# A change to a kernel

A Trainium2 kernel in Tile. Each change is traced through the code before it is run; then its result is given, and at the end why.

## The inputs

From the reference program:

~~~python
D_MODEL = 1024
BATCH = 1
SEQ = 256
DEPTH = 2
N_MIXERS = 2
N_SB_LAYERS = (DEPTH + 1) // 2
N_MLA_LAYERS = DEPTH // 2
Q_BLOCK = 128
EPS = 1e-6
SB_HEADS = 16
SB_HEAD_DIM = D_MODEL // SB_HEADS
MLA_HEADS = 16
MLA_Q_LORA = 256
MLA_KV_LORA = 128
MLA_NOPE_DIM = 64
MLA_ROPE_DIM = 32
MLA_V_DIM = 64
ROPE_THETA = 10000.0
D_FF = 2816
FFN_RESIDUAL_WEIGHT = 0.5
N_NORMS_PER_LAYER = 6
N_A_LAYERS = DEPTH // 2
N_B_LAYERS = DEPTH - N_A_LAYERS
PLE_DIM = 256
NORM_EPS = 1e-6
GATED_NORM_EPS = 1e-5
SSM_EXPAND = 2
D_INNER = SSM_EXPAND * D_MODEL
SSM_HEADDIM = 64
SSM_HEADS = D_INNER // SSM_HEADDIM
SSM_GROUPS = 8
SSM_HPG = SSM_HEADS // SSM_GROUPS
SSM_STATE = 128
CONV_K = 4
CONV_DIM = D_INNER + 2 * SSM_GROUPS * SSM_STATE
D_IN_PROJ = D_INNER + CONV_DIM + SSM_HEADS
SSD_CHUNK = 128
HEAD_DIM = 64
N_Q_HEADS = D_MODEL // HEAD_DIM
N_KV_HEADS = 2
Q_PER_KV = N_Q_HEADS // N_KV_HEADS
WINDOW = 128
ROT_DIM = HEAD_DIM // 4
ROPE_THETA_2 = 500000.0
PEER_HEADS = 8
N_KEYS = 128
def setup_inputs(seed=0):
    out = dict(first_inputs(seed))
    for name, value in second_inputs(seed + 1).items():
        if name != "x":
            out[name + "_2"] = value
    return out
def setup_inputs(seed=0):
    import zlib
    import numpy as np
    out = dict(_drawn_inputs(seed))
    spreads = {}
    factors = {'ssm_conv_b_2': 3.175,
     'ssm_D_2': 2.99,
     'kv_norm_2': 5.363,
     'kv_b_2': 5.688,
     'attn_norm_2': 8.0,
     'q_b_2': 8.0,
     'sinks_2': 8.0,
     'o_b_2': 15.421,
     'ple_norm_2': 6.93}
    for name, (base, spread) in spreads.items():
        noise = np.random.default_rng([zlib.crc32(name.encode()), seed]).standard_normal(out[name].shape)
        drawn = base * np.exp(spread * noise) if base else spread * noise
        out[name] = __import__('jax').numpy.asarray(drawn.astype(out[name].dtype))
    for name, factor in factors.items():
        out[name] = (out[name] * factor).astype(out[name].dtype)
    return out
~~~

## The kernel

This version passes the check below. Parts that the changes do not touch are left out, as marked.

~~~python
import math
from contextlib import ExitStack
import numpy as np
import concourse.bass as bass
import concourse.tile as tile
from concourse import mybir
from concourse._compat import with_exitstack
F32 = mybir.dt.float32
F32R = mybir.dt.float32r
BF16 = mybir.dt.bfloat16
F16 = mybir.dt.float16
I32 = mybir.dt.int32
U32 = mybir.dt.uint32
AF = mybir.ActivationFunctionType
ALU = mybir.AluOpType
AX = mybir.AxisListType
PSUM = bass.MemoryType.PSUM
P = 128
D = 1024
KD = D // P
T = 2
S = 256
NEG = -1.0e30
VERY_NEG = -3.0e38
DFF = 2816
NCH = DFF // 256
NHB = DFF // P
GC = {}
# ... lines 29 to 36 left out
NGC = _n
ROWS = {}
# ... lines 39 to 46 left out
NROW = _n
STAIR = [16 // (a + 1) for a in range(16)]
STAIR_OFF = [sum(STAIR[:a]) for a in range(16)]
NCAND = sum(STAIR)
VFROM = 30
UTICK = 1.3
EMP = 0
EM = lambda nc, h: nc.gpsimd if EMP & 1 << h % 2 else nc.vector
MEET = lambda nc: nc.gpsimd
GW = 2.6
LO0 = 24
LO1 = 72
LOS = 2
CW = 1.0
HS0 = 1
FF = 3
MAN0 = 4
MANE = {mybir.EngineType.DVE}
ELAG = 1
HOT = "gaga"
GSCALE = 2.0 ** 15
HEAD = 4
TLAG = 1
SBLEAD = 1
MLAPOOL = (7, 8)
AHEAD = 4
OLAG = 2
SSM_ORDER = (8, 9, 10, 11, 4, 5, 6, 7, 2, 3)
LEAD = 7
LATE = 6
MLAG = 1
NLAG = 2
LENT = 4
NOT_LENDING = ("mamba", "peer0", "peer1", "final")
VAHEAD = 8
RAW = 4
CONV = 3
NA = 4
NB = 4
GA = 1
REGION = {mybir.EngineType.PE, mybir.EngineType.Activation, mybir.EngineType.DVE,
          mybir.EngineType.Pool}
class Unit:
    def __init__(self, ap, kb, cols):
        self.ap, self.kb, self.cols, self.n = ap, kb, cols, kb * cols
        self.eng = None
        self.hi = self.lo = None
class Stream:
    RAW = RAW
    CONV = CONV
# ... lines 97 to 110 left out
    def enter(self):
        self.phase += 1
        self.extra, self.lent = None, 0
    def lend(self, pool, n):
        self.extra, self.lent = pool, n
    def lend_ahead(self, places):
        self.ahead = places, self.phase + 1
    def dma(self, upto):
        while self.d < min(upto, len(self.units)):
            u = self.units[self.d]
            raw = self.k.sp.tile([P, 1024], F32, tag="raw", bufs=self.RAW, name="raw")
            self.k.nc.sync.dma_start(raw[:, : u.n], u.ap)
            self.raw[self.d] = raw
            self.d += 1
    def place(self, u):
# ... lines 126 to 133 left out
        for way in ways:
# ... lines 135 to 138 left out
            if len(live) < bufs:
                live.append(self.c)
                return pool, bufs
        return None
    def conv(self, upto):
        nc = self.k.nc
        while self.c < min(upto, len(self.units)):
# ... lines 146 to 152 left out
            if isinstance(pool, list):
                hi, lo = pool[0]
                pool.append(pool.pop(0))
            else:
                hi = pool.tile([P, 1024], F32R, tag="whi", bufs=bufs, name="whi")
                lo = pool.tile([P, 1024], F32R, tag="wlo", bufs=bufs, name="wlo")
# ... lines 159 to 164 left out
            self.c += 1
    def take(self, n=1, conv=True):
        self.i += self.held
        self.held = n
        self.conv(self.i + n + (AHEAD if conv else 0))
        assert self.c >= self.i + n
        return self.units[self.i : self.i + n]
class HT:
    def __init__(self, hi, lo, r=None):
        self.hi, self.lo, self.r = hi, lo, r
    def blk(self, k, sl):
        return self.hi[:, k, sl], self.lo[:, k, sl]
class HTs:
    def __init__(self, parts):
        self.parts = parts
    def blk(self, k, sl):
        return self.parts[k // 8].blk(k % 8, sl)
class Next:
    def __init__(self, k, gname, where="ht", late=False):
        pool = k.hp if where == "ht" else k.kvp if where == "at" else where
        where = where if where in ("ht", "at") else "hs"
        self.late = late
        self.k, self.gname = k, gname
        self.both = pool.tile([P, 2, KD, S], F32R, tag=where, name=where)
        self.hi, self.lo = self.both[:, 0], self.both[:, 1]
        rm = k.sm.tile([P, 2, T], F32, tag="r", bufs=3, name="r")
        self.r, self.ms = rm[:, 0, :], rm[:, 1, :]
        self.src = [k.x[:, t, :] for t in range(T)]
    def blk(self, k, sl):
        return self.hi[:, k, sl], self.lo[:, k, sl]
    def trans(self, t):
        k = self.k
        self.trs = [k.tr(), k.tr()]
        for b in (0, 1, 4, 5, 2, 3, 6, 7):
            k.nc.tensor.transpose(
                self.at(b), self.src[t][:, b * P : (b + 1) * P], k.ident
            )
    def at(self, b):
        j = b // 4 * 2 + b % 2
        return self.trs[b // 2 % 2][:, j * P : (j + 1) * P]
    def splits(self, t, pairs=range(4)):
        sl = slice(t * P, (t + 1) * P)
        for pr in pairs:
            for b in (2 * pr, 2 * pr + 1):
                self.k.nc.scalar.activation(self.hi[:, b, sl], self.at(b), AF.Copy,
                                            scale=self.k.gcol(self.gname, b))
            for b in (2 * pr, 2 * pr + 1):
                self.k.nc.vector.scalar_tensor_tensor(
                    self.lo[:, b, sl], self.at(b), self.k.gcol(self.gname, b),
                    self.hi[:, b, sl].bitcast(F32), ALU.mult, ALU.subtract)
    def stats(self, t, pool):
        ts = slice(t, t + 1)
        self.k.rstd(self.r[:, ts], self.k.sumsq_x(t, pool), D, 1e-6, ms=self.ms[:, ts])
class Kern:
    def __init__(self, ctx, tc, aps):
        self.ctx, self.tc, self.nc, self.a = ctx, tc, tc.nc, aps
        nc = self.nc
        self.cp = ctx.enter_context(tc.tile_pool(name="const", bufs=1))
        self.sp = ctx.enter_context(tc.tile_pool(name="stream", bufs=1))
        self.hp = ctx.enter_context(tc.tile_pool(name="ht", bufs=1))
        self.sm = ctx.enter_context(tc.tile_pool(name="small", bufs=2))
        self.ps = ctx.enter_context(tc.tile_pool(name="acc", bufs=3, space=PSUM))
        self.pt = ctx.enter_context(tc.tile_pool(name="tr", bufs=2, space=PSUM))
        self.nm = 0
        self.bg = None
        self.credit = 0.0
        self.last_act = None
        self.nx = self.region = self.spec = self.spec_next = self.kvp = None
    def consts(self):
        nc, cp = self.nc, self.cp
        self.x = cp.tile([P, T, D], F32, name="x")
        for t in range(T):
            nc.scalar.dma_start(self.x[:, t, :], self.a["x"][t * P : (t + 1) * P, :])
        self.gc = cp.tile([P, NGC], F32, name="gc")
        nc.scalar.dma_start(self.gc, self.a["gcols"])
        self.ident = cp.tile([P, P], F32, name="ident")
        nc.gpsimd.memset(self.ident, 0.0)
        nc.gpsimd.affine_select(
            out=self.ident, in_=self.ident, compare_op=ALU.not_equal, fill=1.0,
            base=0, pattern=[[-1, P]], channel_multiplier=1,
        )
        self.identb = cp.tile([P, P], BF16, name="identb")
        nc.gpsimd.tensor_copy(self.identb, self.ident)
        self.mhalf = cp.tile([P, 16], F32, name="mhalf")
        nc.gpsimd.memset(self.mhalf, -0.5)
    def tri(self, pool, name, dtype, n, keep, other, base, step, mult):
        t = pool.tile([P, n], dtype, name=name)
        self.nc.gpsimd.memset(t, keep)
        self.nc.gpsimd.affine_select(
            out=t, in_=t, compare_op=ALU.is_ge, fill=other, base=base,
            pattern=[[step, n]], channel_multiplier=mult,
        )
        return t
    def row(self, pool, name, tag=None, bufs=1):
        off, w = ROWS[name]
        t = pool.tile([P, w], F32, tag=tag or ("row_" + name), bufs=bufs, name="row_" + name)
        self.nc.scalar.dma_start(t, self.a["rows"][0:1, off : off + w].broadcast_to([P, w]))
        return t
    def gcol(self, name, i=0):
        c = GC[name] + i
        return self.gc[:, c : c + 1]
    def mm3(self, out, lh, ll, rh, rl, start, stop):
        mm = self.nc.tensor.matmul
        mm(out, lh, rh, start=start, stop=False, skip_group_check=True)
        mm(out, lh, rl, start=False, stop=False, skip_group_check=True)
        mm(out, ll, rh, start=False, stop=stop, skip_group_check=True)
    def split(self, src, shape, tag, pool, bufs=1):
        hi = pool.tile(shape, F32R, tag=tag + "h", bufs=bufs, name=tag + "h")
        lo = pool.tile(shape, F32R, tag=tag + "l", bufs=bufs, name=tag + "l")
        self.split_into(hi, lo, src)
        return hi, lo
    def split_into(self, hi, lo, src, gain=None):
        nc = self.nc
        if gain is None:
            nc.scalar.copy(hi, src)
            nc.vector.tensor_tensor(lo, src, hi.bitcast(F32), ALU.subtract)
        else:
            nc.scalar.activation(hi, src, AF.Copy, scale=gain)
            nc.vector.scalar_tensor_tensor(
                lo, src, gain, hi.bitcast(F32), ALU.mult, ALU.subtract
            )
    def rstd(self, out, ss, n, eps, mul=1.0, ms=None):
        w = 1.0 / (mul * mul)
        g = self.nc.gpsimd
        ms = out if ms is None else ms
        g.tensor_scalar(ms, ss, w / n, w * eps, ALU.mult, ALU.add)
        g.tensor_tensor(out, ms, self.mhalf[:, : out.shape[1]], ALU.pow)
    def junk(self, pool):
        if isinstance(pool, bass.AP):
            return pool
        return pool.tile([P, D], BF16, tag="junk", bufs=1, name="junk")
    def sumsq_x(self, t, pool):
        s1 = self.sm.tile([P, 1], F32, tag="s1", bufs=4, name="s1")
        self.nc.scalar.activation(self.junk(pool), self.x[:, t, :], AF.Square, accum_out=s1)
        return s1
    def begin(self, pool):
        if self.nx is None:
            gname, where = self.spec
            self.nx = Next(self, gname, where or pool, where is None)
            if not self.nx.late:
                self.nx.trans(0)
                self.nx.splits(0)
                self.nx.stats(0, pool)
        nx, self.nx = self.nx, None
        return nx
    def tail_mid(self, t, left):
        if t == 1 and left == self.when and self.nx is not None:
            self.nx.trans(0)
    def tail_step(self, t, sq, fin, pool=None):
        if t == 0:
# ... lines 315 to 318 left out
            if self.spec_next is not None and self.spec_next[1] is not None:
                self.nx = Next(self, *self.spec_next)
                self.when = 0 if self.s.held < 3 else 1
            return
        nx = self.nx
        self.tail_mid(1, 0)
        if nx is not None:
            nx.splits(0, range(3))
        sq(1)
        for h in range(2):
            fin(1, h)
        if nx is not None:
            nx.splits(0, range(3, 4))
            nx.stats(0, pool)
    def open_region(self):
        self.region = ExitStack()
        self.region.enter_context(self.tc.manual_schedule(engines=REGION))
    def close_region(self):
        if self.region is not None:
            self.region.close()
            self.region = None
    def second(self, nx, pool):
        if nx.late:
            return
        nx.trans(1)
        nx.splits(1)
    def head_done(self, nx, pool):
        nx.stats(1, pool)
        self.s.conv(self.s.i + self.s.held + AHEAD)
        self.close_region()
    def head_units(self):
        return HEAD if self.s.lent >= 4 else 3
    def tick(self, budget=1.0):
        self.credit = min(self.credit + budget, budget) if self.bg is None else self.credit + budget
        while self.bg is not None and self.credit > 0:
            try:
                self.credit -= next(self.bg) or 1.0
            except StopIteration:
                self.bg = None
                self.credit = 0.0
    def drain_bg(self):
        while self.bg is not None:
            self.tick()
        self.credit = 0.0
    def chunk_n(self, acc, ht, units, kb0, nk, t, cols):
        k = kb0
        for u in units:
            for kk in range(u.kb):
                sl = slice(t * P, (t + 1) * P)
                self.mm3(
                    acc[:, t, :cols], ht.hi[:, k, sl], ht.lo[:, k, sl],
                    u.hi[:, kk, :], u.lo[:, kk, :], k == 0, k == nk - 1,
                )
                k += 1
    def nat(self, acc, ht, cols, head=None, mid=None, tick=0):
        i = 0
        while i < 4:
            at_head = head is not None and i == 0
            n = self.head_units() if at_head else 1
            us = self.s.take(n, conv=not at_head)
            for t in range(T):
                for j, u in enumerate(us):
                    if at_head and t == 0 and j == n - 1:
                        self.second(ht, head)
                    self.chunk_n(acc, ht, [u], 2 * (i + j), KD, t, cols)
            if at_head:
                self.head_done(ht, head)
            i += n
            self.tick(tick * n)
            if mid is not None and i in mid:
                mid[i]()
    def wide(self, accs, ht, nk, head=None, mid=None, tail=None):
        k = 0
        while k < nk:
            at_head = head is not None and k == 0
            end = min(max(self.s.lent, 3), 4)
            at_tail = tail is not None and k == nk - end
            n = end if at_tail else self.head_units() if at_head else 1
            us = self.s.take(n, conv=not at_head)
            if at_tail:
                assert self.bg is None
                self.open_region()
            for t in range(T):
                for j, u in enumerate(us):
                    if at_head and t == 0 and j == n - 1:
                        self.second(ht, head)
                    if at_tail:
                        self.tail_mid(t, n - j)
                    for h in range(2):
                        sl = slice(t * P, (t + 1) * P)
                        hs = slice(h * 512, (h + 1) * 512)
                        self.mm3(
                            accs[t][:, h, :], *ht.blk(k + j, sl),
                            u.hi[:, 0, hs], u.lo[:, 0, hs], k + j == 0, k + j == nk - 1,
                        )
                if at_tail:
                    self.tail_step(t, *tail)
            if at_head:
                self.head_done(ht, head)
            k += n
            if mid is not None and k in mid:
                mid[k]()
            self.tick(n)
    def chunk_t(self, acc, ht, nk, kb0, units):
        k = kb0
        for u in units:
            for kk in range(u.kb):
                for b in range(u.cols // P):
                    self.mm3t(acc[:, b // 2, (b % 2) * S : (b % 2 + 1) * S], u, kk, b, ht, k, nk)
                k += 1
    def mm3t(self, out, u, kk, b, ht, k, nk):
        mm = self.nc.tensor.matmul
        wh, wl = u.hi[:, kk, b * P : (b + 1) * P], u.lo[:, kk, b * P : (b + 1) * P]
        first, last = k == 0 and b % 2 == 0, k == nk - 1
        mm(out, wh, ht.hi[:, k, :], start=first, stop=False, skip_group_check=True)
        mm(out, wh, ht.lo[:, k, :], start=False, stop=False, skip_group_check=True)
        mm(out, wl, ht.hi[:, k, :], start=False, stop=last, skip_group_check=True)
    def log_exp_table(self):
        with ExitStack() as es:
            if self.last_act is not None:
                es.enter_context(self.tc.issue_after(self.last_act))
            self.nc.scalar.preload_act_table_set("natural_log_exp_and_others")
            return self.traced()
    def traced(self):
        return self.nc.cur_bb.bb.instructions[-1]
    def acc(self):
        return self.ps.tile([P, 2, 512], F32, tag="acc", name="acc")
    def tr(self):
        return self.pt.tile([P, 512], F32, tag="tr", name="tr")
    def post_norm(self, accs, grow, pool, mul):
        nc = self.nc
        r, tmp = {}, {}
        def sq(t):
            s1 = self.sm.tile([P, 1], F32, tag="s1", bufs=4, name="s1")
            nc.scalar.activation(
                self.junk(pool).rearrange("p (h c) -> p h c", h=2), accs[t], AF.Square, accum_out=s1
            )
            r[t] = self.sm.tile([P, 1], F32, tag="rp", bufs=4, name="rp")
            self.rstd(r[t], s1, D, 1e-6, mul)
            for h in range(2):
                hs = slice(h * 512, (h + 1) * 512)
                tmp[t, h] = pool.tile([P, 512], F32, tag="ptmp", bufs=3, name="ptmp")
                nc.vector.tensor_tensor(tmp[t, h], accs[t][:, h, :], grow[:, hs], ALU.mult)
        def fin(t, h):
            xt = self.x[:, t, h * 512 : (h + 1) * 512]
            nc.vector.scalar_tensor_tensor(xt, tmp[t, h], r[t], xt, ALU.mult, ALU.add)
        return sq, fin, pool
    def add_x(self, accs, pool):
        def fin(t, h):
            xt = self.x[:, t, h * 512 : (h + 1) * 512]
            self.nc.vector.tensor_tensor(xt, xt, accs[t][:, h, :], ALU.add)
        return (lambda t: None), fin, pool
    def chunk_units(self, name, n, cols=512, kb=2):
        a = self.a[name]
        return [Unit(a[i], kb, cols) for i in range(n)]
    def wide_units(self, ap, nk):
        return [Unit(ap[k * P : (k + 1) * P, :], 1, 1024) for k in range(nk)]
    def ffn_units(self, l, w):
        a = self.a["ffn_in"]
        u = [Unit(a[l, w, i], 2, 512) for i in range(NCH * 4)]
        return u + self.wide_units(self.a["ffn_out"][l, w], NHB)
    def ffn(self, l, w):
        nc = self.nc
        with self.tc.tile_pool(name=f"ffn{l}{w}", bufs=1, reuse_waits="tile") as p:
            ht = self.begin(p)
            hid = HT(
                p.tile([P, NHB, S], F32R, name="hidh"), p.tile([P, NHB, S], F32R, name="hidl")
            )
            pend = None
            def flush():
                nonlocal pend
                if pend is None:
                    return
                c, hs = pend
                pend = None
                tr = self.tr()
                for j in range(2):
                    for t in range(T):
                        nc.tensor.transpose(
                            tr[:, j * S + t * P : j * S + (t + 1) * P],
                            hs[t][:, j * P : (j + 1) * P], self.ident,
                        )
                sl = slice(2 * c, 2 * c + 2)
                self.split_into(
                    hid.hi[:, sl, :].rearrange("p a b -> p (a b)"),
                    hid.lo[:, sl, :].rearrange("p a b -> p (a b)"), tr,
                )
            for c in range(NCH):
                acc = self.acc()
                self.nat(acc, ht, 512, p if c == 0 else None, {2: flush})
                if c == 0:
                    grow = self.row(p, f"post{l}{w}")
                hs = []
                for t in range(T):
                    r = ht.r[:, t : t + 1]
                    sg = p.tile([P, 256], F32, tag="sg", bufs=4, name="sg")
                    nc.scalar.activation(sg, acc[:, t, 0:256], AF.Silu, scale=r)
                    self.last_act = self.traced()
                    hd = p.tile([P, 256], F32, tag="hd", bufs=4, name="hd")
                    nc.vector.scalar_tensor_tensor(
                        hd, acc[:, t, 256:512], r, sg, ALU.mult, ALU.mult
                    )
                    hs.append(hd)
                pend = (c, hs)
            accs = [self.acc(), self.acc()]
            self.wide(accs, hid, NHB, mid={3: flush}, tail=self.post_norm(accs, grow, p, 0.5))
    def ot_pair(self, ot, pr, V, A):
        nc = self.nc
        o = self.tr()
        for hh in range(2):
            h = 2 * pr + hh
            b = slice(64 * hh, 64 * hh + 64)
            Ah = A(h)
            nc.tensor.matmul(o[b, 0:256], V(0, h), Ah[:, 0:256], start=True, stop=False,
                             skip_group_check=True)
            nc.tensor.matmul(o[b, 128:256], V(1, h), Ah[:, 256:384], start=False, stop=True,
                             skip_group_check=True)
        self.split_into(ot.hi[:, pr, :], ot.lo[:, pr, :], o[:, 0:256])
    def sb_units(self):
        return self.wide_units(self.a["sb_v"], 8) + self.chunk_units("sb_qk", 16) + \
            self.wide_units(self.a["sb_out"], 8)
    def sb(self):
        nc = self.nc
        with self.tc.tile_pool(name=f"sb", bufs=1, reuse_waits="tile") as p:
            ht = self.begin(p)
            accs = [self.acc(), self.acc()]
            self.wide(accs, ht, KD, head=p)
            grow = self.row(p, "postm0")
            smask = self.tri(p, "smask", BF16, P, 0.0, NEG, -1, 1, -1)
            ones = p.tile([P, 2, P], F32, name="ones")
            nc.gpsimd.memset(ones, -1.0)
            nc.gpsimd.affine_select(
                out=ones[:, 0, :], in_=ones[:, 0, :], compare_op=ALU.is_ge, fill=0.0, base=0,
                pattern=[[-1, P]], channel_multiplier=1)
            minus = p.tile([P, 2, P], F32R, name="minus")
            nc.gpsimd.tensor_copy(minus, ones)
            nu, nones = minus[:, 0, :], minus[:, 1, :]
            qT = p.tile([P, 8, S], F32, name="qT")
            kT = p.tile([P, 8, S], F32, name="kT")
            V = p.tile([P, T, D], F32, name="V")
            ot = HT(p.tile([P, 8, S], F32R, name="oth"), p.tile([P, 8, S], F32R, name="otl"))
# ... lines 560 to 562 left out
            def logits(n):
                zz = self.acc()
                for hh in range(2):
                    b, z = slice(64 * hh, 64 * hh + 64), zz[:, hh, :]
                    mm(z[:, 0:256], kT[b, n, 0:128], qT[b, n, :], start=True, stop=False,
                       skip_group_check=True)
# ... lines 569 to 572 left out
                e = p.tile([P, 2, 384], F32, tag="sbe", bufs=2, name="sbe")
# ... lines 574 to 579 left out
            def weights(zz, sp):
# ... lines 581 to 588 left out
                A = p.tile([P, 2, 384], F32, tag="A", bufs=2, name="A")
# ... lines 590 to 592 left out
            def steps():
                zs, As = {}, {}
                for n in range(10):
                    if 0 <= n - 2:
                        A = As.pop(n - 2)
                        self.ot_pair(ot, n - 2, lambda t, h: V[:, t, h * 64 : (h + 1) * 64],
                                     lambda h: A[:, h % 2, :])
                    if n < 8:
                        zs[n] = logits(n)
# ... lines 602 to 611 left out
            for c in range(4):
                acc = self.acc()
                for i in range(4):
                    self.chunk_t(acc, ht, KD, 2 * i, self.s.take(1))
                    if c > 0 and i % 2 == 1:
                        next(gen)
# ... lines 618 to 621 left out
                nc.vector.tensor_tensor(
                    kT[:, 2 * c : 2 * c + 2, :], acc[:, 1, :].rearrange("p (a b) -> p a b", a=2),
                    rb2, ALU.mult)
            self.out_product(ot, gen, SBLEAD, lambda accs: self.post_norm(accs, grow, p, 1.0))
    def spread(self, pool, r):
        tr = self.tr()
        for t in range(T):
            self.nc.tensor.matmul(
                tr[:, t * P : (t + 1) * P], r[:, t : t + 1].broadcast_to([P, P]), self.ident,
                start=True, stop=True, skip_group_check=True)
        rb = pool.tile([P, S], F32, name="rb")
        self.nc.scalar.copy(rb, tr[:, 0:S])
        return rb
    def rope_table(self, p, pos_name, freq_name, n):
        nc = self.nc
        fr = self.row(p, freq_name)
        posi = p.tile([P, T], I32, name="posi")
        nc.scalar.dma_start(posi, self.a[pos_name])
        pos = p.tile([P, T], F32, name="pos")
        nc.vector.tensor_copy(pos, posi)
        ang = p.tile([P, T, n], F32, name="ang")
        for t in range(T):
            nc.vector.tensor_scalar(ang[:, t, :], fr, pos[:, t : t + 1], None, ALU.mult)
        kk = p.tile([P, T, n], F32, name="kk")
# ... lines 646 to 657 left out
        sin = p.tile([P, T, n], F32, name="sin")
        cos = p.tile([P, T, n], F32, name="cos")
        half = p.tile([P, 1], F32, name="halfpi")
        nc.gpsimd.memset(half, math.pi / 2)
        nc.scalar.activation(sin, ang, AF.Sin)
        nc.scalar.activation(kk, ang, AF.Abs)
        nc.scalar.activation(cos, kk, AF.Sin, bias=half, scale=-1.0)
        self.last_act = self.traced()
        self.log_exp_table()
        return cos, sin
    def rope(self, p, dst1, dst2, x1, x2, cos, sin, shape, eng=None):
# ... lines 669 to 672 left out
        t1, t2, t3, t4 = (
            p.tile([P, *shape], F32, tag=f"rt{way}{j}", bufs=2 if eng is None else 1, name=f"rt{j}")
# ... lines 675 to 683 left out
    def soft_pair(self, p, sc, scale, nsink=None, sink=None):
        nc = self.nc
        cols = (slice(0, 128), slice(128, 384))
        mx = p.tile([P, T, 2], F32, tag="mx", bufs=3, name="mx")
        for t, sl in enumerate(cols):
            nc.vector.tensor_reduce(mx[:, t, :], sc[:, :, sl], AX.X, ALU.max)
        z = p.tile([P, T, 2], F32, tag="z", bufs=3, name="z")
        if sink is None:
            nc.vector.tensor_scalar(mx, mx, -scale, None, ALU.mult)
        else:
            es = p.tile([P, T, 2], F32, tag="es", bufs=3, name="es")
# ... lines 695 to 697 left out
        pr = p.tile([P, 2, 384], F32, tag="pr", bufs=3, name="pr")
# ... lines 699 to 713 left out
    def soft_tr(self, p, pr):
        nc = self.nc
        PT = p.tile([P, 2, 384], F32, tag="PT", bufs=3, name="PT")
        for hh in range(2):
            tr = self.tr()
            for b in range(3):
                nc.tensor.transpose(
                    tr[:, b * P : (b + 1) * P], pr[:, hh, b * P : (b + 1) * P], self.ident
                )
            nc.scalar.copy(PT[:, hh, :], tr[:, 0:384])
        return PT
    def soft_attn(self, p, ot, scores, soft, V, tail, filler=None):
        def steps():
            ps, pts = {}, {}
            for n in range(8 + OLAG):
# ... lines 729 to 736 left out
                if 0 <= q < 8:
                    PT = pts.pop(q)
# ... lines 739 to 744 left out
        self.out_product(ot, steps(), 4 + OLAG, tail)
    def out_product(self, ot, steps, lead, tail):
        self.bg, self.credit = steps, 0.0
        for _ in range(lead):
            self.tick()
        accs = [self.acc(), self.acc()]
        self.wide(accs, ot, KD, tail=tail(accs))
    def mla_units(self):
        us = self.chunk_units("mla_in", 4, 416) + self.chunk_units("mla_uq", 3) + \
            self.wide_units(self.a["mla_ukn"], 1) + self.wide_units(self.a["mla_uv"], 1) + \
            self.wide_units(self.a["mla_out"], 8)
        for n in MLAPOOL:
            us[n].eng = self.nc.gpsimd
        return us
    def mla(self):
        nc = self.nc
        with self.tc.tile_pool(name=f"mla", bufs=1, reuse_waits="tile") as p:
# ... lines 762 to 764 left out
            pe = early.enter_context(
                self.tc.tile_pool(name="mla_in", bufs=1, reuse_waits="tile"))
# ... lines 767 to 769 left out
            cT = HT(p.tile([P, 3, S], F32R, name="cth"), p.tile([P, 3, S], F32R, name="ctl"))
            cn = pe.tile([P, T, 416], F32, name="cn")
            rr = p.tile([P, T, 2], F32, name="rr")
            ss = p.tile([P, T, 2], F32, name="css")
            em = p.tile([P, T], F32, name="em")
# ... lines 775 to 798 left out
            kT = p.tile([96, 16, S], F32, name="kT")
            krn = p.tile([P, T, 1, 32], F32, name="krn")
            for t in range(T):
                kr = pe.tile([P, 1, 32], F32, tag="kr", bufs=2, name="kr")
# ... lines 803 to 806 left out
            q = pe.tile([P, T, 16, 96], F32, name="q")
# ... lines 808 to 839 left out
            qT = p.tile([96, 16, S], F32, name="qT")
# ... lines 841 to 852 left out
            late = early.enter_context(
                self.tc.tile_pool(name="mla_out", bufs=1, reuse_waits="tile"))
            grow = self.row(late, "postm1")
            ot = HT(p.tile([P, 8, S], F32R, name="oth"), p.tile([P, 8, S], F32R, name="otl"))
            V = p.tile([P, T, D], F32, name="V")
            def values():
                (u,) = self.s.take(1)
                for t in range(T):
                    acc = self.acc()
                    for h in range(2):
                        sl = slice(t * P, (t + 1) * P)
                        hs = slice(h * 512, (h + 1) * 512)
                        self.mm3(acc[:, h, :], cT.hi[:, 2, sl], cT.lo[:, 2, sl], u.hi[:, 0, hs],
                                 u.lo[:, 0, hs], True, True)
                    nc.vector.tensor_scalar(V[:, t, :].rearrange("p (h c) -> p h c", h=2), acc,
                                            rr[:, t, 1:2], None, ALU.mult)
            scale = 1.0 / math.sqrt(96.0)
            def scores(h, sc):
                k = dict(start=False, stop=False, **kw)
                mm(sc[:, 0:128], qT[:, h, 0:128], kT[:, h, 0:128], start=True, stop=False, **kw)
                mm(sc[:, 128:384], qT[:, h, 128:256], kT[:, h, :], **k)
                mm(sc[:, 0:128], self.identb, cmask, **k)
                mm(sc[:, 256:384], self.identb, cmask, **k)
# ... lines 876 to 879 left out
    def mamba_units(self):
        zx = self.chunk_units("ssm_zx", 48)
        us = zx[:8] + [Unit(self.a["ssm_dt"], 8, 32)]
        for c in SSM_ORDER:
            us += zx[4 * c : 4 * c + 4]
        return us + self.wide_units(self.a["ssm_out"], 16)
    def mamba(self):
        nc = self.nc
        with self.tc.tile_pool(name=f"mamba", bufs=1, reuse_waits="tile") as p:
            mm = nc.tensor.matmul
            early = ExitStack()
            pe = early.enter_context(
                self.tc.tile_pool(name="mamba_in", bufs=1, reuse_waits="tile"))
            ht = self.begin(pe)
            zs = p.tile([P, 16, S], F32, name="zs")
            for c in range(2):
                acc = self.acc()
                self.nat(acc, ht, 512, pe if c == 0 else None)
                for t in range(T):
                    zn = pe.tile([P, 512], F32, tag="zn", bufs=2, name="zn")
# ... lines 900 to 907 left out
                if c == 0:
                    hs = Next(self, "ssm", pe)
                    for t in range(T):
                        hs.src[t] = pe.tile([P, D], F32, tag="hn", bufs=1, name="hn")
# ... lines 912 to 920 left out
            ones = p.tile([P, P], F32, name="ones")
            nc.gpsimd.memset(ones, 1.0)
            sel = p.tile([96, 32], BF16, name="sel")
# ... lines 924 to 926 left out
            nsel = p.tile([96, 32], BF16, name="nsel")
            nc.vector.tensor_scalar(nsel, sel, -1.0, None, ALU.mult)
            xs = p.tile([P, 16, S], F32, name="xs")
            bc = pe.tile([P, 16, S], F32, name="bc")
            dt = p.tile([P, T, 32], F32, name="dt")
# ... lines 932 to 939 left out
            dtT = pe.tile([32, S], F32, name="dtT")
# ... lines 941 to 947 left out
            e = p.tile([P, T, 32], F32, name="dte")
# ... lines 949 to 955 left out
            av = p.tile([P, T, 32], F32, name="av")
            nc.vector.tensor_tensor(av, dt, alog.unsqueeze(1).broadcast_to([P, T, 32]), ALU.mult)
            parts = p.tile([96, S], BF16, name="parts")
            def sums():
# ... lines 960 to 962 left out
                rest = p.tile([32, S], F32, name="rest")
                nc.scalar.mul(rest, tr[0:32, 0:256], -1.0)
                for b in range(3):
                    bs = slice(32 * b, 32 * b + 32)
                    nc.scalar.copy(parts[bs, :], rest)
                    if b < 2:
                        back = p.tile([32, S], BF16, tag="back", bufs=2, name="back")
                        nc.scalar.copy(back, rest)
                        nc.vector.tensor_tensor(rest, rest, back, ALU.subtract)
            X = p.tile([P, T, 2048], F32, name="X")
            cbs = p.tile([P, 8, 384], F32, name="cbs")
            def values(g):
                for t in range(T):
                    tr = self.tr()
                    for j in range(4):
                        nc.tensor.transpose(tr[:, j * P : (j + 1) * P],
                                            xs[:, 4 * g + j, t * P : (t + 1) * P], self.ident)
                    nc.vector.tensor_tensor(
                        X[:, t, g * 512 : (g + 1) * 512].rearrange("p (h d) -> p h d", d=64),
                        tr.rearrange("p (h d) -> p h d", d=64),
                        dt[:, t, 8 * g : 8 * g + 8].unsqueeze(2).broadcast_to([P, 8, 64]), ALU.mult)
            def cb(g):
                cp_ = self.tr()
                Bt, Ct = bc[:, g, :], bc[:, 8 + g, :]
                mm(cp_[:, 0:256], Bt[:, 0:128], Ct, start=True, stop=False, **kw)
                mm(cp_[:, 256:384], Bt[:, 128:256], Ct[:, 128:256], start=False, stop=True, **kw)
                nc.scalar.copy(cbs[:, g, :], cp_[:, 0:384])
            def side():
                for g in range(8):
                    cb(g)
                    yield 1.0
                for g in range(4):
                    values(g)
                    yield 1.0
            for n, c in enumerate(SSM_ORDER):
# ... lines 998 to 1012 left out
                else:
                    for b in range(4):
                        blk = (c - 4) * 4 + b
                        u = acc[:, b // 2, (b % 2) * S : (b % 2 + 1) * S]
                        cv = pe.tile([P, S], F32, tag="cv", bufs=3, name="cv")
# ... lines 1018 to 1027 left out
            late = early.enter_context(
                self.tc.tile_pool(name="mamba_out", bufs=1, reuse_waits="tile"))
            pre = self.log_exp_table()
            ys = self.hp.tile([P, 2, KD, S], F32R, tag="ht", name="ys")
            yt = HTs([
                HT(ys[:, 0], ys[:, 1]),
                HT(p.tile([P, 8, S], F32R, name="yth2"), p.tile([P, 8, S], F32R, name="ytl2")),
            ])
            def pair_m(pr):
# ... lines 1037 to 1049 left out
                E = late.tile([P, 2, 384], F32, tag="E", bufs=2, name="E")
                with self.tc.issue_after(pre):
                    nc.scalar.activation(E, sg[:, :, 0:384], AF.Exp)
                M = late.tile([P, 2, 384], F32, tag="M", bufs=MLAG + 1, name="M")
# ... lines 1054 to 1056 left out
            def pair_y(pr, M, yg):
# ... lines 1058 to 1069 left out
                sq = late.tile([P, S], F32, tag="sq", bufs=2 + NLAG, name="sq")
                nc.scalar.activation(sq, yg[:, j, :], AF.Square)
                return sq
            eps5 = p.tile([P, 1], F32, name="eps5")
            nc.gpsimd.memset(eps5, 1e-5)
            def group_norm(g, yg, sqs):
# ... lines 1076 to 1078 left out
                r = late.tile([P, S], F32, tag="gr", bufs=2, name="gr")
# ... lines 1080 to 1082 left out
                for j in range(2):
                    pr = 2 * g + j
                    yn = late.tile([P, S], F32, tag="yn", bufs=2, name="yn")
# ... lines 1086 to 1088 left out
            def groups():
                ms, norms = [], []
                for pr in range(15 + MLAG + NLAG):
# ... lines 1092 to 1096 left out
                    if 0 <= q < 16:
                        if q % 2 == 0:
                            yg = late.tile([P, 2, S], F32, tag="yg", bufs=2, name="yg")
# ... lines 1100 to 1112 left out
    def shared_kv(self, kvp, ht):
        nc = self.nc
        with self.tc.tile_pool(name=f"kvtmp", bufs=1, reuse_waits="tile") as p:
            cos, sin = self.rope_table(p, "pos2", "freq2", 8)
            self.cos2 = kvp.tile([P, T, 8], F32, name="cos2")
            self.sin2 = kvp.tile([P, T, 8], F32, name="sin2")
# ... lines 1119 to 1125 left out
            kT = kvp.tile([P, 2, S], F32, name="kT2")
            V = kvp.tile([P, T, 128], F32, name="V2")
            for t in range(T):
                kv = p.tile([P, 128], F32, tag="kvn", bufs=2, name="kvn")
# ... lines 1130 to 1133 left out
                kd = p.tile([P, 2, 2, 64], F32, tag="kd", bufs=2, name="kd")
# ... lines 1135 to 1146 left out
    def swa_units(self):
        q = self.chunk_units("swa_q", 8)
        return q[:4] + self.chunk_units("kv_w", 2, 256, 4) + q[4:] + \
            self.wide_units(self.a["swa_o"], 8)
    def swa(self):
        nc = self.nc
        with self.tc.tile_pool(name=f"swa", bufs=1, reuse_waits="tile") as p:
            mm = nc.tensor.matmul
            ht = self.begin(p)
            q = p.tile([P, T, D], F32, name="q")
# ... lines 1157 to 1167 left out
            nsk = p.tile([P, 16], F32, name="nsk")
            nc.vector.tensor_scalar(nsk, sk, -1.0, None, ALU.mult)
            mask = p.tile([P, 384], BF16, name="wmask")
# ... lines 1171 to 1188 left out
            qT = p.tile([P, 8, S], F32, name="qT")
# ... lines 1190 to 1198 left out
            ot = HT(p.tile([P, 8, S], F32R, name="oth"), p.tile([P, 8, S], F32R, name="otl"))
            def scores(h, sc):
                pr, b, g = h // 2, slice(64 * (h % 2), 64 * (h % 2) + 64), h // 8
                kw = dict(start=False, stop=False, skip_group_check=True)
                mm(sc[:, 0:128], qT[b, pr, 0:128], self.kT2[b, g, 0:128], start=True, stop=False,
                   skip_group_check=True)
                mm(sc[:, 128:384], qT[b, pr, 128:256], self.kT2[b, g, :], **kw)
                mm(sc, self.identb, mask, **kw)
            def soft(n, sc):
                hs = slice(2 * n, 2 * n + 2)
                return self.soft_pair(p, sc, 0.125, nsk[:, hs], sk[:, hs])
# ... lines 1210 to 1225 left out
    def v_after(self, c):
        n = 32 - VFROM
        return list(range(max(c - VFROM, 0) * P // n, max(c - VFROM + 1, 0) * P // n))
    def peer(self, l):
# ... lines 1230 to 1233 left out
        with ExitStack() as es:
            def pool(st, name):
                return st.enter_context(
                    self.tc.tile_pool(name=f"{name}{l}", bufs=1, reuse_waits="tile"))
            p = pool(es, "peer")
            WA, WB = 64, 80
            Wa = p.tile([P, WA, S], F32, name="Wa")
            Wb = Wc = None
            hs = Next(self, f"peer{l}", p)
            key2 = p.tile([P, 2, S], F16, name="key2")
            gate2 = p.tile([P, 2, S], F32, name="gate2")
# ... lines 1245 to 1248 left out
            keys = tk.tile([P, 2, P], F32, name="keys")
            qt = []
            tv = tk.tile([P, T, 2, 8, 16], F32, name="tv")
            ti = tk.tile([P, T, 2, 8, 16], U32, name="ti")
            flushed = built = 0
            def W(i0, i1):
                if i1 <= WA:
                    return Wa[:, i0:i1, :]
                return Wc[:, i0 - WA : i1 - WA, :] if i1 <= WB else Wb[:, i0 - WB : i1 - WB, :]
            def half_scores():
                for c in range(4):
# ... lines 1260 to 1262 left out
                    for t in range(T):
# ... lines 1264 to 1267 left out
                        s = tk.tile([P, 4, P], F32, tag="s", bufs=2, name="s")
# ... lines 1269 to 1271 left out
                        for b in range(4):
                            hd, cc = 2 * c + b // 2, b % 2
                            s2 = tk.tile([P, P], F32, tag="s2", bufs=2, name="s2")
# ... lines 1275 to 1281 left out
            def choose():
                tf = tk.tile([P, T, 2, 8, 16], F32, name="tf")
                v.tensor_copy(tf, ti)
                v.tensor_scalar(tf[:, :, 0], tf[:, :, 0], 128.0, None, ALU.mult)
                io = tk.tile([P, NCAND], F32, name="io")
# ... lines 1287 to 1289 left out
                for t in range(T):
                    cs = tk.tile([P, 8, NCAND], F32, tag="cs", bufs=1, name="cs")
                    ci = tk.tile([P, 8, NCAND], F32, tag="ci", bufs=1, name="ci")
# ... lines 1293 to 1302 left out
                    best = tk.tile([P, 8, 16], F32, tag="best", bufs=1, name="best")
                    idx = tk.tile([P, 8, 16], F32, tag="idx", bufs=1, name="idx")
                    eqs = {}
                    for hd in range(8 + ELAG):
                        if hd < 8:
                            s2 = tk.tile([P, NCAND], F32, tag="c2", bufs=2, name="c2")
                            pu = tk.tile([P, 16], U32, tag="pu", bufs=2, name="pu")
                            pf = tk.tile([P, 16], F32, tag="pf", bufs=2, name="pf")
# ... lines 1311 to 1318 left out
                            eq = eqs[hd] = tk.tile([P, 16, NCAND], F32, tag="eq", bufs=ELAG + 1, name="eq")
# ... lines 1320 to 1330 left out
                    dif = tk.tile([P, 8, 16], F32, tag="dif", bufs=1, name="dif")
# ... lines 1332 to 1334 left out
                    zz = tk.tile([P, 8], F32, tag="zz", bufs=1, name="zz")
# ... lines 1336 to 1339 left out
                    ix = tk.tile([P, 3, P], I32, tag="ix", bufs=1, name="ix")
                    fx = tk.tile([P, 2, P], F32, tag="fx", bufs=1, name="fx")
# ... lines 1342 to 1353 left out
                    gh = tk.tile([P, P], F16, tag="gh", bufs=1, name="gh")
# ... lines 1355 to 1359 left out
            def gates():
                nonlocal built
                iof = hot.tile([P, P], F16, name="iof")
# ... lines 1363 to 1380 left out
                for n0 in range(0, S, 8):
                    gp = self.acc()
                    for j in range(0, 8, 2):
                        n = n0 + j
                        eq = hot.tile([P, 2, 2, P], F16, tag="eq", bufs=NB, name="eq")
# ... lines 1386 to 1389 left out
                        A = hot.tile([P, 2, 2, P], F16, tag="A", bufs=NA, name="A")
# ... lines 1391 to 1411 left out
            def search():
                nonlocal Wb, Wc, hot
                yield from half_scores()
                yield from choose()
                self.close_region()
                temp.close()
                Wb = pool(es, "peerb").tile([P, P - WB, S], F32, name="Wb")
                Wc = self.hp.tile([P, WB - WA, S], F32, tag="ht", name="Wc")
                hot = pool(temp, "hot")
                yield from gates()
                temp.close()
            pend = None
            def first_chunk():
                acc = self.acc()
                self.nat(acc, ht, 512, tk)
                gas = []
                for t in range(T):
                    gas.append(tk.tile([P, 512], F32, tag="ga", bufs=2, name="ga"))
                    nc.scalar.activation(gas[t], acc[:, t, :], AF.Gelu, scale=ht.r[:, t : t + 1])
                return gas
            def first_flush(gas):
                nonlocal flushed
                for t in range(T):
                    tr = self.tr()
                    for j in range(4):
                        nc.tensor.transpose(tr[:, j * P : (j + 1) * P],
                                            gas[t][:, j * P : (j + 1) * P], self.ident)
                    nc.scalar.copy(W(0, 4)[:, :, t * P : (t + 1) * P],
                                   tr.rearrange("p (a b) -> p a b", a=4))
                flushed = 4
            def scaled(t):
                hs.src[t] = tk.tile([P, D], F32, tag="q", bufs=2, name="hn")
                nc.gpsimd.tensor_scalar(hs.src[t], self.x[:, t, :], ht.r[:, t : t + 1], None,
                                        ALU.mult)
            def flush():
                nonlocal pend
                if pend is not None:
                    w, ga = pend
                    MEET(nc).tensor_tensor(w, ga, w, ALU.mult)
                    pend = None
            def u_pair(i, tick=0):
# ... lines 1453 to 1465 left out
                if built > 0:
                    ga = gl.tile([P, 512], F32, tag="ga", bufs=GA, name="ga")
# ... lines 1468 to 1476 left out
            for c in range(4):
# ... lines 1478 to 1490 left out
                q = tk.tile([P, 4, S], F32, tag="q", bufs=2, name="q")
# ... lines 1492 to 1503 left out
            def v_split(i):
                return self.split(W(i, i + 1)[:, 0, :], [P, S], "w", vp, 3)
            parts = {0: v_split(0)}
            lent = None
            for c in range(VFROM, 32):
                if self.v_after(c)[0] >= WB and not lent:
                    lent = [self.hp.tile([P, 2, 2, 1024], F32R, tag="ht", name="lent")]
# ... lines 1511 to 1543 left out
    def ple_units(self, l):
        return [Unit(self.a["p"][l].rearrange("p k s -> p (k s)"), 2, S)] + \
            self.wide_units(self.a["ple_proj"][l], 2) + self.wide_units(self.a["ple_gate"][l], 8)
    def ple(self, l):
        nc = self.nc
        with self.tc.tile_pool(name=f"ple{l}", bufs=1, reuse_waits="tile") as p:
            ht = self.begin(p)
            e = p.tile([P, T, 2, 512], F32, name="e")
# ... lines 1552 to 1570 left out
            def sq(t):
                g[t] = p.tile([P, 2, 512], F32, tag="sgm", bufs=2, name="sgm")
                for h in range(2):
                    nc.scalar.activation(g[t][:, h, :], accs[t][:, h, :], AF.Sigmoid,
                                         scale=ht.r[:, t : t + 1])
                for h in range(2):
                    nc.vector.tensor_tensor(g[t][:, h, :], g[t][:, h, :], e[:, t, h, :], ALU.mult)
            def fin(t, h):
                xt = self.x[:, t, h * 512 : (h + 1) * 512]
                nc.vector.tensor_tensor(xt, xt, g[t][:, h, :], ALU.add)
            self.wide(accs, ht, KD, head=p, tail=(sq, fin, p))
    def final(self, out):
        nc = self.nc
        with self.tc.tile_pool(name=f"final", bufs=1, reuse_waits="tile") as p:
            self.close_region()
            grow = self.row(p, "final")
            for t in range(T):
                s1 = self.sumsq_x(t, p)
                r = self.sm.tile([P, 1], F32, tag="rp", bufs=4, name="rp")
                self.rstd(r, s1, D, 1e-6)
                o = p.tile([P, D], F32, tag="o", bufs=2, name="o")
                nc.vector.scalar_tensor_tensor(o, self.x[:, t, :], r, grow, ALU.mult, ALU.mult)
                nc.sync.dma_start(out[t * P : (t + 1) * P, :], o)
    def dump(self, out):
        self.close_region()
        for t in range(T):
            self.nc.sync.dma_start(out[t * P : (t + 1) * P, :], self.x[:, t, :])
ALL = ("ffn00", "sb", "ffn01", "ffn10", "mla", "ffn11", "mamba", "peer0", "ple0", "swa",
       "peer1", "ple1", "final")
NORM = {
# ... lines 1601 to 1606 left out
def build_kernel(ctx: ExitStack, tc: tile.TileContext, aps, out, phases=ALL):
# ... lines 1608 to 1619 left out
    for n, f in enumerate(phases):
        k.spec = NORM.get(f)
        k.spec_next = NORM.get(phases[n + 1]) if n + 1 < len(phases) else None
        if f == "ple0" or f == "swa" and k.kvp is None:
            k.kvp = kv.enter_context(tc.tile_pool(name="kv", bufs=1))
        lent = ExitStack()
        k.s.enter()
        if f not in NOT_LENDING:
            k.s.lend(lent.enter_context(
                tc.tile_pool(name=f"lent_{f}", bufs=1, reuse_waits="tile")),
# ... lines 1630 to 1646 left out
def _c(a):
    return np.ascontiguousarray(a)
def _chunks(w, cols=512, kb=2):
    K, N = w.shape
    a = w.reshape(K // (P * kb), kb, P, N // cols, cols)
    return _c(a.transpose(3, 0, 2, 1, 4)).reshape(-1, P, kb * cols)
# ... lines 1653 to 1655 left out
    def col(v):
        return v.reshape(-1, P).T
# ... lines 1658 to 1720 left out
def kernel(**inputs):
# ... lines 1722 to 1726 left out
    aps = {
        n[3:-5]: nc.dram_tensor(n, v.shape, mybir.dt.from_np(v.dtype), kind="ExternalInput").ap()
        for n, v in arrays.items()
    }
    out = nc.dram_tensor("out_0_dram", (S, D), F32, kind="ExternalOutput").ap()
# ... lines 1732 to 1736 left out
~~~

## The check

Each version is built for the chip and then run in the instruction-level simulator with its race detector on. The run must end, and the outputs must be finite and agree with the reference within bounds. A version can fail by a data race, a semaphore race, a deadlock, NaN or inf, wrong values, a read of memory that it has not written, or a refusal by the build. The simulator fills memory that was never written with NaN and refuses most reads of bytes that still belong to an earlier tile. Tile gives a tile its slot at its first write; tiles of one tag take their slots in the order in which the code first writes them, while other ready work may be reordered; a deadlock over slots is found when the kernel is built.

## Change 1, to the kernel above

~~~diff
--- before.py
+++ after.py
@@ -58,6 +58,9 @@
 LO1 = 72
 LOS = 2
 CW = 1.0
+FNAT = 2
+FM0 = 2
+FENG = lambda nc: nc.gpsimd
 HS0 = 1
 FF = 3
 MAN0 = 4
@@ -503,12 +506,23 @@
                     hid.hi[:, sl, :].rearrange("p a b -> p (a b)"),
                     hid.lo[:, sl, :].rearrange("p a b -> p (a b)"), tr,
                 )
-            for c in range(NCH):
+            hs = Next(self, f"ffn{l}{w}", p)
+            def scaled(t):
+                hs.src[t] = p.tile([P, D], F32, tag="hn", bufs=2, name="hn")
+                FENG(nc).tensor_scalar(hs.src[t], self.x[:, t, :], ht.r[:, t : t + 1], None,
+                                       ALU.mult)
+            def prepare(t):
+                hs.trans(t)
+                hs.splits(t)
+            for c in range(FNAT):
                 acc = self.acc()
-                self.nat(acc, ht, 512, p if c == 0 else None, {2: flush})
+                self.nat(acc, ht, 512, p if c == 0 else None,
+                         {2: flush} if c < FNAT - 1 else {FM0: lambda: prepare(0)})
                 if c == 0:
                     grow = self.row(p, f"post{l}{w}")
-                hs = []
+                    for t in range(T):
+                        scaled(t)
+                hds = []
                 for t in range(T):
                     r = ht.r[:, t : t + 1]
                     sg = p.tile([P, 256], F32, tag="sg", bufs=4, name="sg")
@@ -518,10 +532,24 @@
                     nc.vector.scalar_tensor_tensor(
                         hd, acc[:, t, 256:512], r, sg, ALU.mult, ALU.mult
                     )
-                    hs.append(hd)
-                pend = (c, hs)
+                    hds.append(hd)
+                pend = (c, hds)
+            prepare(1)
+            for c in range(FNAT, NCH):
+                acc = self.acc()
+                for i in range(4):
+                    self.chunk_t(acc, hs, KD, 2 * i, self.s.take(1))
+                    if i == 0:
+                        flush()
+                sg = p.tile([P, 512], F32, tag="sgt", bufs=2, name="sgt")
+                nc.scalar.activation(sg, acc[:, 0, :], AF.Silu)
+                self.last_act = self.traced()
+                nc.vector.tensor_tensor(sg, acc[:, 1, :], sg, ALU.mult)
+                sl = slice(2 * c, 2 * c + 2)
+                self.split_into(hid.hi[:, sl, :].rearrange("p a b -> p (a b)"),
+                                hid.lo[:, sl, :].rearrange("p a b -> p (a b)"), sg)
             accs = [self.acc(), self.acc()]
-            self.wide(accs, hid, NHB, mid={3: flush}, tail=self.post_norm(accs, grow, p, 0.5))
+            self.wide(accs, hid, NHB, tail=self.post_norm(accs, grow, p, 0.5))
     def ot_pair(self, ot, pr, V, A):
         nc = self.nc
         o = self.tr()
~~~

### Trace

1. The hunks in order.
- Constants: `FNAT = 2`, `FM0 = 2`, and `FENG`, which picks GpSimd.
- In `ffn`, a new `hs = Next(self, f"ffn{l}{w}", p)`: pool `p`, tag "hs", [128, 2, 8, 256] F32R, plus an "r" tile in `sm`.
- `scaled(t)`: tag "hn", bufs 2, [128, 1024] F32, from `self.x` and `ht.r`.
- `prepare(t)`: `trans` and `splits` on `hs`, two "tr" PSUM tiles per call.
- The natural-layout loop now runs c in 0..1. Its `mid` becomes `{2: flush}` when c < 1, otherwise `{2: prepare(0)}`. The list `hs` is renamed `hds`.
- New loop, c in 2..10: `chunk_t` into `acc`, `flush()` at i == 0, tag "sgt" bufs 2, and a direct split into `hid` rows 2c, 2c+1.
- `wide` over `hid` loses `mid={3: flush}`.

2. Space. Growth per partition is 16384 (hs) + 8192 (hn) + 4096 (sgt) = 28672 B. The pool `p` then holds hid 45056, hs 16384, hn 8192, sg and hd 8192, sgt 4096, ptmp 6144, junk 2048 and the gain row 4096, which is 94208 B. Raw 16384, whi/wlo 24576, ht 16384, x 8192 and ident/identb near 1 KiB add about 66.5 KB. A lent pool of four places at 8192 B each would add 32768. That is about 194 KB against roughly 208 KiB usable, well over 5 KiB of margin. The lent size sits in lines left out, so the total is approximate; no refusal is shown here.

3. Gain name. `splits` uses `self.k.gcol(self.gname, b)`, so `GC` needs "ffn00" and its siblings. The lines that fill `GC` and `NORM` are left out; nothing printed contradicts the key.

4. `scaled`. It is called in c == 0 after `nat` returns. Inside that `nat`, `head_done` runs `nx.stats(1, pool)`, and `stats(0)` ran in `begin` or `tail_step`, so `ht.r[:, 0:1]` and `[:, 1:2]` both have a writer first. The instruction has SBUF operands only and is a `tensor_scalar` with `ALU.mult`, which this kernel already runs on `nc.gpsimd`, so GpSimd may run it. `self.x` changes only in `fin` at the tail, and Tile orders that write after these reads. The two "hn" slots hold t = 0 and t = 1, so no third request arises.

5. `prepare(0)` runs in c = 1. There `head` is None, so n = 1, and i takes 1, 2, 3, 4; `i in mid` is met at i == 2. `trans(0)` takes both "tr" slots and `splits(0)` reads all eight blocks, so the slots come free for `prepare(1)`. That call follows c = 1's activations and fills columns 128..255 of every block. Both halves of `hs` have writers before `chunk_t` reads `hs.hi[:, k, :]`. The `r` tile of `hs` is neither written nor read.

6. `chunk_t` layout. 512 columns give b = 0..3. Gate blocks b = 0, 1 go to bank `acc[:, 0]` columns 0:256 and 256:512; up blocks b = 2, 3 go to `acc[:, 1]`. `first` is `k == 0 and b % 2 == 0`: at b = 0 the start clears the bank's bits. At b = 1 without start the bits of columns 256:512 are clear, so the write overwrites, as the Trainium skill's PSUM page states for disjoint columns. Both groups then add for k = 1..7. The bits stay set for b = 0's columns because b = 1's matmul has no start. The accumulation is sound.

7. Activation on the new path. Silu reads one PSUM bank into `sg`; `tensor_tensor` takes `acc[:, 1, :]` from PSUM and `sg` from SBUF, one PSUM input, legal. The 512 columns are two blocks of 256 tokens, the shape of `hid.hi[:, 2c:2c+2, :]`. No `r` scale is needed, since `hn` already carries it.

8. Who writes each `hid` row? `pend` is a single slot and only `flush` writes rows from it. By hand:
- c = 0: `pend` is None. The head step takes 3 or 4 units. With 3, i runs 3, 4; with 4, i becomes 4. Either way key 2 is not met, and a flush would do nothing anyway. End: `pend = (0, hds)`.
- c = 1: `c < FNAT - 1` is 1 < 1, false, so `mid` is `{2: lambda: prepare(0)}`. `prepare` calls `trans` and `splits` and never `flush`. End: `pend = (1, hds)`.
- `prepare(1)` also does not flush.
- c = 2, i = 0: `flush()` unpacks (1, hds) and writes rows 2:4; `pend` is None. Afterwards the direct split writes rows 4:6.
- c = 6: `flush` returns at once; rows 12:14 are written directly.
- c = 10: rows 20:22.

9. Could anything else have written rows 0:2? In the old code c = 1 had `{2: flush}`, which wrote chunk 0. The new loop replaces that entry and the tuple (0, hds) is overwritten. No printed line of `ffn` writes `hid.hi[:, 0:2, :]` or `hid.lo[:, 0:2, :]`. All of `ffn`'s changed body is printed.

10. Who reads them? `self.wide(accs, hid, NHB, ...)` starts at k = 0 and calls `mm3(accs[t][:, h, :], *ht.blk(k + j, sl), ...)`, so `hid.hi[:, 0, sl]` and `hid.lo[:, 0, sl]` are the stationary operands of the first matmuls, and k = 1 follows. In ffn00, the first phase, `hid` bytes have had no writer in this tile. They are either untouched memory, filled with NaN, or bytes left by another tile. The read precedes any output.

11. Remaining items. PSUM is 3 × 2 + 2 = 8 banks, unchanged. The dropped `mid={3: flush}` at the tail is harmless, since `pend` is None there. `next` tail norms use "ht", and the old `ht` is now released earlier. No slot cycle appears: chunk 0's `hds` tiles are merely never read, and "hd" has four slots for four tiles.

12. Weighing. The lost chunk is certain on every schedule: rows 0:2 of `hid` have no writer, and the output product reads them in ffn00. The forecast is a failure as a read of never-written memory. A report as NaN is the nearest alternative, because such bytes hold NaN; finite wrong values are less likely.

Verdict before the run: it reads memory that it has not written, or goes out of bounds (chance of passing: 2 in 100).

### Result

The version read memory that it had not written, or went out of bounds.

~~~text
RuntimeError: Attempt to read data for sbuf tensor hidh_134 (id: 19) accessed memory that's uninitialized
~~~

## Trying a fix

Steps 8 to 10 already found this: "hidh_134" is the tile `hidh`, whose rows 0:2 no line writes while `wide` reads them from k = 0. The repair has to flush `pend` (0, hds) during c = 1, before `pend = (c, hds)` replaces it.

~~~diff
--- before.py
+++ after.py
@@ -518,5 +518,5 @@
                 acc = self.acc()
                 self.nat(acc, ht, 512, p if c == 0 else None,
-                         {2: flush} if c < FNAT - 1 else {FM0: lambda: prepare(0)})
+                         {2: flush} if c < FNAT - 1 else {1: flush, FM0: lambda: prepare(0)})
                 if c == 0:
                     grow = self.row(p, f"post{l}{w}")
~~~

At c = 1 every step takes one unit, so key 1 is met and chunk 0 goes to rows 0:2; c = 2 writes rows 2:4 and the direct splits write 4:22. One more "tr" tile is taken and read before `prepare(0)` takes its two, so no slot cycle arises, and SBUF is unchanged. The remaining risk is a value fault in the transposed path that the uninitialised read hid; step 6 and step 7 hold against it. Chance of passing: 93 in 100.

The patched version passed the check.

The pass confirms that chunk 0 now reaches `hid` before the output product reads it, and that no second fault in the transposed path stood behind the read; the patched version was not run on a chip. The patch cures the fault and gives up no part of the change. By the code, the flush could as well stand at key 2, called before `prepare(0)` in the same callback (not run).

## Why change 1 failed

The rule comes from the code: a pending value that is held one deep must be flushed before it is reassigned. Before the change every trip of the loop carried `{2: flush}`, and `mid={3: flush}` in `wide` took the last chunk. A chip would be harmed by the code alone, because the output product would take two blocks of whatever SBUF held (not run).

The trace in hindsight. Steps 8 to 10 decided it, and they hold: one ran `pend` by hand, one looked for another writer and one found the reader. The patched version's pass settles the doubts that rested on left-out lines: the gain names of step 3 and the fit in SBUF of step 2 both held (the total itself was not shown). It also bears out the `chunk_t` layout of step 6.

To carry over. When a change swaps the callback that flushes a one-slot pending value, list by hand for each trip which chunk is pending, flushed and overwritten, and check that every row of the destination has a writer. Look hardest at the last trip of the old-style loop, where the callback differs.
